# Two-layer hybrid of RWKV, latent attention and gated linear recurrence

A Trainium2 kernel in Tile, and a series of changes to it. Each change is traced through the code, then its result is given.

Each of two layers builds normalised features, runs RWKV and LRU branches and an eight-head attention, and writes their gated results to `yT_d`; a last loop multiplies `yT_d` by the output weights, applies the gate row and a layer norm, and stores `x1_d` or `x_out`. Sample attention is unrolled into 48 slots, three per unit of one head and 512 queries, and each slot runs the blocks "A0", scores, "G", "A1", "B", values, "C", sums, "S". `scores` writes exponentials to "pe" or "mxb" tiles, `values` accumulates weighted values in the one "pv" PSUM tile, and `sums` accumulates twice the exponential sum in a "rw" tile through `two`. Tiles of one tag share a fixed number of slots, tracked accesses order readers and writers, and `in_line` adds program order on the tensor, vector and scalar engines during the slots.

## The inputs

The reference program's inputs, by name, type and shape:

~~~text
x_prompt: float32 [1, 128, 1024]
x_sample: float32 [1, 1024, 1024]
state_rwkv: float32 [1, 2, 2, 4, 64, 64]
cache_mla_ckv: float32 [1, 2, 128, 128]
cache_mla_krope: float32 [1, 2, 128, 32]
state_lru: float32 [1, 2, 2, 256]
c: float32 [1, 1024]
c_ctx: float32 [1024]
w_mod: float32 [2, 1024, 3072]
b_mod: float32 [2, 3072]
w_in: float32 [2, 1024, 2464]
rw_w0: float32 [2, 2, 256]
rw_w1: float32 [2, 2, 1024, 64]
rw_w2: float32 [2, 2, 64, 256]
rw_a0: float32 [2, 2, 256]
rw_a1: float32 [2, 2, 1024, 64]
rw_a2: float32 [2, 2, 64, 256]
rw_kk: float32 [2, 256]
rw_ka: float32 [2, 256]
rw_rk: float32 [2, 4, 64]
rw_lnx_g: float32 [2, 256]
rw_lnx_b: float32 [2, 256]
mla_qnorm: float32 [2, 256]
mla_wuq: float32 [2, 256, 768]
mla_kvnorm: float32 [2, 128]
mla_wukv: float32 [2, 128, 1024]
lru_conv_w: float32 [2, 4, 256]
lru_conv_b: float32 [2, 256]
lru_wa: float32 [2, 2, 4, 64, 64]
lru_ba: float32 [2, 2, 256]
lru_wx: float32 [2, 2, 4, 64, 64]
lru_bx: float32 [2, 2, 256]
lru_lambda: float32 [2, 2, 256]
w_out: float32 [2, 1024, 1024]
ln_g: float32 [2, 1024]
ln_b: float32 [2, 1024]
~~~

## The kernel

This version passes the check below. Parts that the changes do not touch are left out, as marked.

~~~python
import math
from contextlib import ExitStack
import numpy as np
import concourse.bass as bass
import concourse.tile as tile
from concourse import bass_utils, mybir
from concourse._compat import with_exitstack
F32 = mybir.dt.float32
F32R = mybir.dt.float32r
AF = mybir.ActivationFunctionType
ALU = mybir.AluOpType
AX = mybir.AxisListType
ADD, SUB, MUL, POW, MAX = ALU.add, ALU.subtract, ALU.mult, ALU.pow, ALU.max
L = 2
D = 1024
NS = 1024
NP = 128
NT = NS + NP
NTILE = NT // 128
KT = D // 128
BLK = 384
NBLK = NT // BLK
NCH = NT // 64
H = 8
ALPHA = (2 * L) ** 0.25
LN_EPS = 1e-5
RMS_EPS = 1e-6
GN_EPS = 64e-5
SM_SCALE = 96 ** -0.5
LWS = -0.5 * math.exp(-0.5)
NKS = 128 + NS
CQ_AT = 6
ORDER = (8, 2, 3, 4, 5, 6, 1, 0, 7)
LRU_AT = 3
WUKV_AT = 13
RW_AT = {9: (8, 0,), 10: (7, 1,), 11: (6, 2,), 12: (5, 3,), 13: (4,)}
PROMPT_AT = ((1, 0), (9, 4))
XW = 1154
V_BM, V_W0, V_A0, V_KK, V_KA, V_RK, V_QN, V_KVN = 0, 24, 28, 32, 34, 36, 38, 40
V_CW, V_CB, V_BA, V_BX, V_LAM, V_H0, NV = 41, 49, 51, 55, 59, 63, 67
C_ID, C_MASK, C_RST, C_SEL, C_HALF, C_KCOS, C_KSIN, C_OM, C_BM, NC_ = 0, 128, 384, 640, 642, 644, 788, 932, 940, 944
FT_LW, FT_LA, FT_K, FT_R, FT_G, FT_XL, FT_GL, FT_GM, NFT = 0, 1, 2, 4, 6, 8, 10, 12, 16
@with_exitstack
def hybrid_kernel(ctx: ExitStack, tc: tile.TileContext, x_in, cT_in, kc_in, rope_in, vec_in,
# ... lines 45 to 49 left out
    PS = bass.MemoryType.PSUM
    cp = ctx.enter_context(tc.tile_pool(name="cp", bufs=1))
    sb = ctx.enter_context(tc.tile_pool(name="sb", bufs=1))
    dr = ctx.enter_context(tc.tile_pool(name="dr", bufs=1, space=bass.MemoryType.DRAM))
    pp = ctx.enter_context(tc.tile_pool(name="pp", bufs=1, space=PS))
    BUFS = {"t": 10, "rw2": 8, "q": 6, "pe": 4, "ls": 2, "ep": 4, "kp": 5, "mxb": 1, "sm": 6, "smr": 2, "abz": 2}
    WORDS = {"t": 3072, "rw2": 516, "ep": 256}
    uid = [0]
    def T(tag, shape, dt=F32, bufs=None):
        uid[0] += 1
        return sb.tile(shape, dt, name=f"{tag}_{uid[0]}", tag=tag, bufs=bufs or BUFS[tag])
    def shaped(v, shape):
        names = "abcdefg"[:len(shape) - 1]
        if len(names) == 1:
            return v
        return v.rearrange(f"p ({' '.join(names)}) -> p {' '.join(names)}", **dict(zip(names[:-1], shape[1:-1])))
    def W(tag, shape, dt=F32):
        n = int(np.prod(shape[1:]))
        return shaped(T(tag, [128, WORDS.get(tag, 512)], dt)[: shape[0], :n], shape)
    def cut(t, at, shape):
        return shaped(t[: shape[0], at:at + int(np.prod(shape[1:]))], shape)
    PB = {"a": 3, "b": 1, "pv": 1, "cx": 1, "rw": 1}
    def P(tag="a"):
        uid[0] += 1
        return pp.tile([128, 1024 if tag == "b" else 512], F32, name=f"ps_{tag}_{uid[0]}", tag=tag, bufs=PB[tag])
    dma = nc.sync.dma_start
    line = dict(on=False, last={})
    def in_line(ins):
        if line["on"]:
            e = ins.ins.engine
            if e in line["last"]:
                tc.add_manual_dep(ins.ins, line["last"][e].name, mybir.DependencyInfo(
                    mybir.DependencyClass.NoSync, mybir.DependencyReason.DATA), reason="order of the slots")
            line["last"][e] = ins.ins
        return ins
    class InLine:
        def __init__(self, eng):
            self.eng = eng
        def __getattr__(self, op):
            return lambda *a, **k: in_line(getattr(self.eng, op)(*a, **k))
    vec_, sca_ = InLine(nc.vector), InLine(nc.scalar)
    def mm(*a, **k):
        return in_line(nc.tensor.matmul(*a, **k))
    def transpose(*a):
        return in_line(nc.tensor.transpose(*a))
    act = sca_.activation
    vtt, vts, vstt = vec_.tensor_tensor, vec_.tensor_scalar, vec_.scalar_tensor_tensor
    gtt = nc.gpsimd.tensor_tensor
    def tap(name, ap, idx=None):
        if name in dbg:
            dma(dbg[name] if idx is None else dbg[name][idx], ap)
    kc = cp.tile([128, NC_], F32, name="kc")
# ... lines 102 to 111 left out
    nhalf = cp.tile([128, 1], F32, name="nhalf")
    vec_.memset(nhalf, -0.5)
    two = cp.tile([128, 64], F32, name="two")
    vec_.memset(two, 2.0)
    nid = cp.tile([128, 4], F32, name="nid")
    vec_.tensor_scalar(nid, ident[:, 96:100], -1.0, None, op0=MUL)
    def rsqrt(out, in_, n, eps, tag="sm"):
        t = T(tag, [128, 16])
        vec_.tensor_scalar(t[:, :n], in_, float(eps), None, op0=ADD)
        gtt(out, t[:, :n], nhalf.to_broadcast([128, n]), op=POW)
    cT = cp.tile([128, 2, KT], F32, name="cT")
    dma(cT, cT_in)
    cS = cp.tile([128, KT, 32], F32, name="cS")
# ... lines 125 to 129 left out
    def dram(shape, name, bufs=1):
        uid[0] += 1
        return dr.tile(shape, F32, name=f"{name}_{uid[0]}", tag=name, bufs=bufs)
    x1_d = dram([NT, D], "x1_d")
    def mm3(ps, pairs):
        n = len(pairs)
        for i_, (ah, al, bh, bl) in enumerate(pairs):
            mm(ps, lhsT=ah, rhs=bh, start=i_ == 0, stop=False)
            mm(ps, lhsT=ah, rhs=bl, start=False, stop=False)
            mm(ps, lhsT=al, rhs=bh, start=False, stop=i_ == n - 1)
    def load_split(dst_h, dst_l, src):
        n = src.shape[2]
        for o in range(0, n, 128):
            m = min(128, n - o)
            for k in range(0, KT, 4):
                raw = W("kp", [128, 4, m])
                dma(raw, src[:, k:k + 4, o:o + m])
                sca_.copy(dst_h[:, k:k + 4, o:o + m], raw)
                vtt(dst_l[:, k:k + 4, o:o + m], raw, dst_h[:, k:k + 4, o:o + m], op=SUB)
    def adaln_begin(l):
        vec = sb.tile([128, NV], F32, name=f"vec{l}", tag="vec", bufs=2)
        dma(vec, vec_in[l])
        modT = sb.tile([128, 16, 2], F32, name=f"modT{l}", tag="modT", bufs=2)
        return vec, modT, dram([2, D], "grow_d", 2)
    def ada_mod(ada, pm, m0, nj):
        vec, modT, _ = ada
        vtt(modT[:, m0:m0 + nj, :], pm[:, 0:2 * nj].rearrange("p (j s) -> p j s", s=2),
            vec[:, V_BM + m0:V_BM + m0 + nj, None].to_broadcast([128, nj, 2]), op=ADD)
    def ada_one(modT):
        vec_.tensor_scalar(modT[:, 8:16, :], modT[:, 8:16, :], 1.0, None, op0=ADD)
    def ada_mm(ps, cw, wm):
        kw = KT // len(wm)
        for k in range(KT):
            g = k % 4
            mm(ps[32 * g:32 * g + 32, :cw], lhsT=cS[:, k, :], rhs=wm[k // kw][:, k % kw, :], start=k < 4, stop=k >= 4)
        row = W("ep", [128, 256])
        vec_.tensor_copy(row[:, :cw], ps[:, :cw])
        return row
    def adaln_all(l, ada):
        for n in range(8):
            w = W("t", [128, KT, 256])
            dma(w, wmod_in[l, n])
            row = ada_mm(P("a"), 256, [w])
            pm = P("rw")
            for j in range(2):
                mm(pm[:, 2 * j:2 * j + 2], lhsT=row[:, 128 * j:128 * j + 128], rhs=sel, start=True, stop=True)
            ada_mod(ada, pm, 2 * n, 2)
        ada_one(ada[1])
    def adaln_piece(l, ada, n, half_):
        o = 128 * half_
        wm = [W("kp", [128, 4, 128]) for _ in range(2)]
        for i, w in enumerate(wm):
            dma(w, wmod_in[l, n, :, 4 * i:4 * i + 4, o:o + 128])
        row = ada_mm(P("a"), 128, wm)
        if n >= 8:
            br = row[0:2, 128:256]
            dma(br, bgate_in[l:l + 1, 256 * (n - 8) + o:256 * (n - 8) + o + 128].to_broadcast([2, 128]))
        row = row[:, 0:128]
        yield
        pm = P("a")
        if n < 8:
            mm(pm[:, 0:2], lhsT=row, rhs=sel, start=True, stop=True)
            ada_mod(ada, pm, 2 * n + half_, 1)
            if (n, half_) == (7, 1):
                ada_one(ada[1])
        else:
            mm(pm[0:2, 0:128], lhsT=sel, rhs=row, start=True, stop=True)
            gr = W("ep", [128, 128])
            vtt(gr[0:2], pm[0:2, 0:128], br, op=ADD)
            dma(ada[2][:, 256 * (n - 8) + o:256 * (n - 8) + o + 128], gr[0:2])
    def first_weights(l):
        wh, wl = W("t", [128, KT, 288], F32R), W("t", [128, KT, 288], F32R)
        load_split(wh, wl, wtk_in[l, :, :, 0:288])
        return wh, wl
    xs_, ufs = {}, {}
    def load_x(l, i, tag="rw2"):
        xs_[l, i] = [W(tag, [128, 512]) for _ in range(2)]
        for j in range(2):
            dma(xs_[l, i][j], (x_in if l == 0 else x1_d)[128 * i:128 * i + 128, 512 * j:512 * j + 512])
    def norm_x(l, i):
        st = T("sm", [128, 16])
        for j, xt in enumerate(xs_[l, i]):
            vec_.bn_stats(st[:, 6 * j:6 * j + 6], xt)
        mv = T("sm", [128, 16])
        vec_.bn_aggr(mv[:, 0:2], st[:, 0:12].rearrange("p (a b) -> p a b", a=2))
        rsqrt(mv[:, 2:3], mv[:, 1:2], 1, LN_EPS)
        for xt in xs_[l, i]:
            vts(xt, xt, mv[:, 0:1], mv[:, 2:3], op0=SUB, op1=MUL)
    def norm_u(l, modT, i, tag="rw2"):
        s = 0 if i < NS // 128 else 1
        for hf, xt in enumerate(xs_[l, i]):
            ps = P(("rw", "cx")[hf])
            for j in range(4):
                transpose(ps[:, 128 * j:128 * j + 128], xt[:, 128 * j:128 * j + 128], ident)
            uf = W(tag, [128, 4, 128])
            for j in range(4):
                k = 4 * hf + j
                act(uf[:, j, :], ps[:, 128 * j:128 * j + 128], AF.Identity, bias=modT[:, k, s:s + 1], scale=modT[:, 8 + k, s:s + 1])
            yield uf
    for i in ORDER[:2]:
        load_x(0, i)
        norm_x(0, i)
# ... lines 232 to 234 left out
    for l in range(layers):
        last = l == L - 1
        vec, modT, gate_row = ada
        def vc(base, i=0, n=1):
            return vec[:, base + i:base + i + n]
        hv = sb.tile([128, 24], F32, name=f"hv{l}", tag="hv", bufs=2)
# ... lines 241 to 246 left out
        sp = sb.tile([128, 24], F32, name=f"sp{l}", tag="sp", bufs=2)
# ... lines 248 to 264 left out
        def make_u(i):
            b, bt = divmod(i, 3)
            if b not in Ub:
                Ub[b] = W("t", [128, KT, BLK], F32R), W("t", [128, KT, BLK], F32R)
            cs = slice(128 * bt, 128 * bt + 128)
            for hf, uf in enumerate(ufs[l, i] if (l, i) in ufs else norm_u(l, modT, i)):
                hi = Ub[b][0][:, 4 * hf:4 * hf + 4, cs]
                vec_.tensor_copy(hi, uf)
                gtt(Ub[b][1][:, 4 * hf:4 * hf + 4, cs], uf, hi, op=SUB)
# ... lines 274 to 283 left out
        wcs = sb.tile([128, 2, NCH, 2], F32, name=f"wcs{l}", tag="wcs", bufs=1)
        w2 = sb.tile([128, 2, 256], F32, name=f"w2_{l}", tag="w2", bufs=1)
        dma(w2, w2_in[l])
        bon = sb.tile([128, NCH, 2], F32, name=f"bon{l}", tag="bon", bufs=1)
        wh, wl = w1
        ckvh = sb.tile([128, 1280], F32R, name=f"ckvh{l}", tag="ckvh", bufs=1)
        ckvl = sb.tile([128, 1280], F32R, name=f"ckvl{l}", tag="ckvl", bufs=1)
        kvrow = sb.tile([128, 128], F32, name=f"kvrow{l}", tag="kvrow", bufs=1)
# ... lines 292 to 296 left out
        def u_tile(i):
            h_, l_ = Ub[i // 3]
            cs = slice(128 * (i % 3), 128 * (i % 3) + 128)
            return [(h_[:, k, cs], l_[:, k, cs], wh[:, k, :], wl[:, k, :]) for k in range(KT)]
# ... lines 301 to 349 left out
            def qmm(o, tag):
                pq = P(tag)
                mm3(pq[:, :BLK], [(wq_h[:, k, o:o + 128], wq_l[:, k, o:o + 128], *cqs[b % 2][k]) for k in range(2)])
                return pq[:, :BLK]
# ... lines 354 to 400 left out
        lru_fin = sb.tile([128, 4], F32, name=f"lf{l}", tag="lf", bufs=1)
# ... lines 402 to 416 left out
        def lru_piece(f, p):
# ... lines 418 to 426 left out
            for e in range(2):
# ... lines 428 to 438 left out
                vstt(q_, q_, 1.0, tr, ADD, MUL)
                act(tr, pi[:, :n], AF.Tanh, bias=hv[:, 12 + ci:13 + ci], scale=0.5)
                vstt(tr, tr, 1.0, xc, ADD, MUL)
                ab.append((a_, tr, q_))
            for a_, b_, q_ in ab:
                act(q_, q_, AF.Sqrt, scale=-0.25)
            for e, (a_, b_, q_) in enumerate(ab):
                ci = 2 * e + f
                vtt(b_, b_, q_, op=MUL)
                h0 = 0.0 if p == 2 else vc(V_H0, ci) if p == 0 else st["h"][e][:, 511:512] if e == 0 else st["h"][e][:, 0:1]
                av, bv = (a_, b_) if e == 0 else (a_[:, ::-1], b_[:, ::-1])
# ... lines 450 to 454 left out
            if p == 2:
                vec_.tensor_copy(lru_fin[:, f:f + 1], h[0][:, n - 1:n])
                vec_.tensor_copy(lru_fin[:, 2 + f:3 + f], h[1][:, 0:1])
            for c0, hf, hb in ((NS, h[0], h[1]),) if p == 2 else ((0, st["h"][0], h[1]), (512, h[0], st["h"][1])):
                gl = W("rw2", [128, n])
                dma(gl, gate_d[2 + f, :, c0:c0 + n])
                vtt(hf, hf, hb, op=ADD)
                vstt(hf, hf, 0.5, gl, MUL, MUL)
                i0 = c0 // 128
                dma(yT_d[i0:i0 + n // 128, :, 6 + f, :].rearrange("i p t -> p i t"), hf.rearrange("p (i t) -> p i t", t=128))
        inv_d = dram([NTILE, 2, 2, 128], "inv_d")
        def rwkv_tile(i):
            D4 = [128, 2, 2, 128]
            fl = lambda t: t.rearrange("p d f t -> p (d f t)")
            rk, nkk = W("rw2", D4), W("mxb", [128, 2, 128])
            dma(rk, rk_d[i])
            r_, k_ = rk[:, 0], rk[:, 1]
            for eo in range(2):
                src = inv_d[i, 0, eo, 0:1]
                dma(nkk[64 * eo:64 * eo + 64], bass.AP(tensor=src.tensor, offset=src.offset, ap=[[0, 64], [256, 2], [1, 128]]))
            hid = W("ep", [128, 2, 128])
            dma(hid, hid_d[i])
            for f in range(2):
                vstt(nkk[:, f], k_[:, f], vc(V_KK, f), nkk[:, f], MUL, MUL)
            tw, ta = W("rw2", D4), W("rw2", D4)
            for d, tag in enumerate(("cx", "rw")):
                ps = shaped(P(tag), D4)
                rows = slice(64 * d, 64 * d + 64)
                for a in range(2):
                    for f in range(2):
                        mm(ps[:, a, f], lhsT=w2[rows, a, 128 * f:128 * f + 128], rhs=hid[rows, a], start=True, stop=True)
                for a, t_ in enumerate((tw, ta)):
                    for f in range(2):
                        b_ = 4 * a + 2 * d + f
                        act(t_[:, d, f], ps[:, a, f], AF.Tanh, bias=hv[:, b_:b_ + 1], scale=0.5)
            lw_, Lc = tw, W("rw2", D4)
            act(fl(lw_), fl(tw), AF.Copy, bias=LWS, scale=LWS)
            f1 = lambda t, d: t[:, d].rearrange("p f t -> p (f t)")
            vec_.tensor_tensor_scan(f1(Lc, 0), rst, f1(lw_, 0), 0.0, op0=MUL, op1=ADD)
            vec_.tensor_tensor_scan(f1(Lc, 1)[:, ::-1], rst, f1(lw_, 1)[:, ::-1], 0.0, op0=MUL, op1=ADD)
            q0, q1 = (0, 0) if i == NTILE - 1 else (2 + 2 * i, 16 - 2 * i)
            ch = lambda t: t.rearrange("p f (c t) -> p (f c) t", c=2)
            for d in range(2):
                zr, bk = W("abz", [128, 2, 2, 2, 64]), W("ls", [128, 2, 2, 2, 64])
                z, r, b, k = (t[:, :, :, x].rearrange("p f c t -> p (f c) t") for t in (zr, bk) for x in range(2))
                act(r, ch(Lc[:, d]), AF.Exp)
                act(b, ch(Lc[:, d]), AF.Exp, scale=-1.0)
                if d == 0:
                    sca_.copy(wcs[:, 0, q0:q0 + 2].rearrange("p q f -> p f q"), zr[:, :, :, 1, 63])
                else:
                    sca_.copy(wcs[:, 1, q1:q1 + 2].rearrange("p q f -> p f q"), zr[:, :, ::-1, 1, 0])
                at_, of_, end_ = (slice(1, 64), slice(0, 63), 0) if d == 0 else (slice(0, 63), slice(1, 64), 63)
                sca_.copy(z[:, :, end_], ch(nkk)[:, :, end_])
                vtt(z[:, :, at_], r[:, :, of_], ch(nkk)[:, :, at_], op=MUL)
                vtt(r, r, ch(r_), op=MUL)
                for f in range(2):
                    act(bk[:, f, :, 1], ta[:, d, f].rearrange("p (c t) -> p c t", c=2), AF.Identity, bias=omk[:, f:f + 1], scale=kah[:, f:f + 1])
                vtt(k, k, ch(k_), op=MUL)
                vtt(k, k, b, op=MUL)
                vstt(ta[:, d], ta[:, d], 1.0, nkk, ADD, MUL)
                vstt(b, ch(ta[:, d]), -0.5, b, MUL, MUL)
                for t_, t_d in ((zr, zr_d), (bk, bk_d)):
                    dma(t_d[d, i], t_)
        kt, ktp, wk, wv = [], [], [], []
        def split_wukv():
            for j, (tag, to) in enumerate((("kp", wk), ("q", wv))):
                to += [W(tag, [128, 512], F32R) for _ in range(2)]
                raw = W("kp", [128, 512])
                dma(raw, wukv_in[l, :, 512 * j:512 * j + 512])
                sca_.copy(to[0], raw)
                vtt(to[1], raw, to[0], op=SUB)
        def rope_keys():
            ktT = [T("t", [128, 3072]) for _ in range(2)]
            kt.extend(shaped(t_[:, 0:2 * NKS].bitcast(F32R), [128, 2, NKS]) for t_ in ktT)
            ktp.extend(t_[:, 2 * NKS:2 * NKS + 512].bitcast(F32R) for t_ in ktT)
            one = W("ls", [128, 512])
            vec_.memset(one[96:100], 1.0)
            ktz = [(k_[:, e], NKS) for k_ in kt for e in range(2)] + [(k_, 512) for k_ in ktp]
            for n_, (k_, n) in enumerate(ktz):
                nc.gpsimd.memset(k_[96:128, 0:n].bitcast(F32), 0.0)
                if n_ % 2 == 0:
                    for o in range(0, n, 384):
                        m = min(384, n - o)
                        nc.gpsimd.tensor_copy(k_[96:100, o:o + m], one[96:100, :m])
            for o, n, src in ((0, 128, krc_in[l]), (128, 512, krT_d[:, 128:640]), (640, 512, krT_d[:, 640:1152]), (NKS, 128, krT_d[:, NKS:NKS + 128])):
                raw = W("ep" if n < 512 else "pe", [128, n])
                dma(raw[64:96, :n], src)
                for b in range(2):
                    if o < NKS:
                        dh, dl, rr = kt[b][64:96, 0, o:o + n], kt[b][64:96, 1, o:o + n], raw[64:96, :n]
                    else:
                        dh, dl = (k_[64:96, 256 * b:256 * b + 256].rearrange("p (h t) -> p h t", h=2) for k_ in ktp)
                        rr = raw[64:96, None, :n].to_broadcast([32, 2, n])
                    sca_.copy(dh, rr)
                    vtt(dl, rr, dh, op=SUB)
        ada_todo = [(l, ada, n, h_) for n in range(8, 12) for h_ in range(2)] if l == 0 else []
        if l + 1 < layers:
# ... lines 552 to 556 left out
        order = [FT_XL, FT_XL + 1, FT_GL, FT_GL + 1, FT_K, FT_K + 1, FT_R, FT_R + 1, FT_LW, FT_LA, FT_G, FT_G + 1,
                 FT_GM, FT_GM + 1, FT_GM + 2, FT_GM + 3]
        def feature(n_, j):
            t, o = order[n_], 128 * ((n_ + 2) % 3)
            ps = P("a")
# ... lines 562 to 640 left out
        def val(i):
            return V0[:, i, :] if i < 6 else V1[:, 512 * (i - 6):512 * (i - 5)] if i < 9 else Vp
        def value(i):
            ps = P("a")
            ks = slice(128 * i, 128 * i + 128)
            mm3(ps, [(ckvh[:, ks], ckvl[:, ks], wv[0], wv[1])])
            (vec_.tensor_copy if i % 2 else sca_.copy)(val(i), ps)
        for i in range(9):
            value(i)
        lnx = sb.tile([128, 2, 2, 64], F32, name=f"lnx{l}", tag="lnx", bufs=1)
# ... lines 651 to 664 left out
        U_ = cut(s5, 1792, [128, 16, 16])
        X = cut(s5, 2048, [128, 16, 16])
        XO = cut(s5, 2304, [128, 16, 16])
# ... lines 668 to 679 left out
            def load(dst, src_d, p0, n):
                f_, b_ = fc[0] // 2, bc[0] // 2
                src = src_d[0, f_, p0:p0 + 1, 0, 0, 0, 0:1]
                dma(dst.rearrange("p d f s z t -> p d (f s z t)"),
                    bass.AP(tensor=src.tensor, offset=src.offset, ap=[[512, n], [128 * 512 * (NTILE + b_ - f_), 2], [1, 512]]))
# ... lines 685 to 687 left out
        def win_products(i, s):
# ... lines 689 to 700 left out
            for eo in range(2):
                K_ = half_(1 - eo)
# ... lines 703 to 708 left out
        def win_transposes(i):
# ... lines 710 to 712 left out
            for d, f in units:
                for s in range(2):
                    for z in range(2):
                        for eo in range(2):
                            R_ = half_(eo)
# ... lines 718 to 721 left out
        def inv_load(i):
            abz = wsets[i]["abz"]
            for eo in range(2):
                R_ = half_(eo)
                dst = N_d[0, 0, eo, 0:64, :]
                dma(bass.AP(tensor=dst.tensor, offset=dst.offset, ap=[[64, 64], [2 * 4160, 8], [1, 64]]),
                    abz[R_].rearrange("p d f s t -> p (d f s) t"))
            for d in range(2):
                src = N_d[d, 0, 0, 0:1, 0:1]
                dma(U_[96 * d:96 * d + 32], bass.AP(tensor=src.tensor, offset=src.offset, ap=[[1040, 32], [64, 16], [1, 16]]))
        def inv_blocks16():
            vec_.tensor_copy(flat(U_)[32:64], flat(U_)[96:128, ::-1])
            nc.gpsimd.memset(X[0:64], 0.0)
            nc.gpsimd.memset(flat(X)[0:64, ::17], 1.0)
            for t in range(15, 0, -1):
                n = 16 - t
                tv = tmp[0:64, 0:t * n].rearrange("p (a b) -> p a b", a=t)
                gtt(tv, U_[0:64, 0:t, t:t + 1].to_broadcast([64, t, n]), X[0:64, t:t + 1, t:16].to_broadcast([64, t, n]), op=MUL)
                gtt(X[0:64, 0:t, t:16], X[0:64, 0:t, t:16], tv, op=ADD)
# ... lines 741 to 753 left out
        def inv_blocks():
            for o, t_, ttt in ((1, BdT, vtt), (0, Bd, gtt)):
                ttt(t_.rearrange("p d a (b j) -> p (d a) b j", b=4), Bdc[:, o, :, None, :].to_broadcast([128, 8, 4, 16]),
                    bmask[:, None, :, None].to_broadcast([128, 8, 4, 16]), op=MUL)
# ... lines 758 to 772 left out
        def load_v(q):
            w, s = wsets[q // 2], q % 2
            f_, b_ = wins[q // 2][0][s], wins[q // 2][1][s]
            lo, hi = min(f_, b_), max(f_, b_)
            for sv in svs[q % 2]:
                for eo in range(2):
                    src = v_d[64 * lo:64 * lo + 1, eo]
                    dma(sv[half_(1 - eo), eo].rearrange("p d f v -> p d (f v)"),
                        bass.AP(tensor=src.tensor, offset=src.offset, ap=[[256, 64], [64 * 256 * (hi - lo), 2], [1, 128]]))
            steps[q] = w, s, *(sv if f_ < b_ else sv[:, :, ::-1] for sv in svs[q % 2])
        def set_state(q):
            ST, sv = state[q], steps[q][2]
            sca_.copy(sv[0:64, 0], ST[0:64])
            sca_.copy(sv[64:128, 1], ST[64:128])
        def new_state():
            return T("st", [128, 2, 2, 64], bufs=3)
        pX = P("cx")
        pR, pY = v4(pX[:, 0:256]), v4(pX[:, 256:512])
        def from_state(q, x, ps):
            w, s, sv, _ = steps[q]
            at = (s, 1 - s)
            for d, f in units:
                for eo in range(2):
                    mm(ps[half_(eo), d, f, :], lhsT=w["ezr"][:, eo, d, f, at[d], x, :], rhs=sv[:, eo, d, f, :], start=True, stop=True)
        def chain_in(q):
            from_state(q, 0, pR)
            from_state(q, 1, pY)
            rs = steps[q, "rs"] = T("rs", [128, 2, 2, 64], bufs=1)
            vec_.tensor_copy(rs, pR)
            ys = steps[q, "ys"] = T("ys", [128, 2, 2, 64], bufs=2)
            sca_.copy(ys, pY)
        def chain_solve(q):
            w, s, _, sc = steps[q]
            at, rs = (s, 1 - s), steps[q, "rs"]
            for d, f in units:
                for eo in range(2):
                    h_ = half_(eo)
                    mm(pR[h_, d, f, :], lhsT=w["tt"][h_, d, f, at[d], :], rhs=rs[h_, d, f, :], start=True, stop=True)
            vec_.tensor_copy(sc[0:64, 0], pR[0:64])
            sca_.copy(sc[64:128, 1], pR[64:128])
        def chain_state(q):
# ... lines 814 to 818 left out
            SN = new_state()
            vtt(SN, pR, state[q], op=ADD)
            vtt(SN, SN, wcs[:, :, q, :, None].to_broadcast([128, 2, 2, 64]), op=MUL)
            if q == 1:
                dma(st_out[l], SN)
                SN = STs
# ... lines 825 to 838 left out
        def group_norm(c0, n):
# ... lines 840 to 878 left out
            for eo in range(2):
                R_ = slice(64 * eo, 64 * eo + 64)
# ... lines 881 to 889 left out
        def keys(h, bs=range(3)):
            b = h % 2
            hs = slice(64 * h, 64 * h + 64)
            for o in (384 * j for j in bs):
                ps = P("a")
                mm3(ps[0:64, :384], [(wk[0][:, hs], wk[1][:, hs], ckvh[:, o:o + 384], ckvl[:, o:o + 384])])
                dh, dl = (kt[b][0:64, e, o:o + 384] for e in range(2))
                sca_.copy(dh, ps[0:64, :384])
                vtt(dl, ps[0:64, :384], dh, op=SUB)
        def prompt_keys(g):
            ps = P("a")
            for j in range(4):
                hs = slice(64 * (4 * g + j), 64 * (4 * g + j) + 64)
                mm3(ps[0:64, 128 * j:128 * j + 128], [(wk[0][:, hs], wk[1][:, hs], ckvh[:, NKS:], ckvl[:, NKS:])])
            sca_.copy(ktp[0][0:64], ps[0:64])
            vtt(ktp[1][0:64], ps[0:64], ktp[0][0:64], op=SUB)
# ... lines 906 to 909 left out
        def load_q(u):
            h, q0 = u["h"], u["q0"]
            qh, qo = u["qh"], u["qo"] = qs_[u["i"] % 3]
            ql = qo[0:96].bitcast(F32)
            qr = qr_d[128 * (h // 4):128 * (h // 4) + 128].rearrange("(m h) t -> m h t", h=4)
            if q0 < NS:
                dma(ql[0:64], qn_d[64 * h:64 * h + 64, q0:q0 + 512])
                dma(ql[64:96], qr[:, h % 4, q0:q0 + 512])
            else:
                dma(ql[0:64].rearrange("p (h t) -> p h t", h=4), qn_d[64 * h:64 * (h + 4), q0:].rearrange("(h p) t -> p h t", h=4))
                dma(ql[64:96].rearrange("p (h t) -> p h t", h=4), qr[:, :, q0:])
        def split_q(u):
            qh, qo = u["qh"], u["qo"]
            ql = qo[0:96].bitcast(F32)
            sca_.copy(qh[0:96], ql)
            gtt(qo[0:96], ql, qh[0:96], op=SUB)
            u["mx"], u["m1"] = T("sm", [128, 16]), T("sm", [128, 16])
        def max_q(u, qt):
            ps = P("b")
            for o in (0, 512):
                mm(ps[:, o:o + 512], lhsT=u["qh"][0:96, 128 * qt:128 * qt + 128], rhs=kt[u["h"] % 2][0:96, 0, o:o + 512], start=True, stop=True)
            vec_.tensor_reduce(u["mx"][:, qt:qt + 1], ps, axis=AX.X, op=MAX)
        def max_last(u):
            qh, mx, m1 = u["qh"], u["mx"], u["m1"]
            smp = u["q0"] < NS
            pn = u["pn"] = P("b")
            for qt in range(4):
                cs = slice(128 * qt, 128 * qt + 128)
                mm(pn[:, cs], lhsT=qh[0:96, cs], rhs=kt[u["h"] % 2][0:96, 0, 1024:NKS] if smp else ktp[0][0:96, cs], start=True, stop=True)
            vec_.tensor_reduce(mx[:, 4:8] if smp else m1[:, 0:4], pn[:, 0:512].rearrange("p (a b) -> p a b", a=4), axis=AX.X, op=MAX)
            if smp:
                vtt(m1[:, 0:4], mx[:, 0:4], mx[:, 4:8], op=MAX)
        def max_rows(u):
            pt = u["pn"][:, 512:640]
            mm(pt[96:100], lhsT=u["m1"][:, 0:4], rhs=ident, start=True, stop=True)
            for q_ in range(4):
                act(u["qh"][96:100, 128 * q_:128 * q_ + 128], pt[96:100], AF.Copy, scale=nid[96:100, q_:q_ + 1])
        def parts(u):
            if u["q0"] < NS:
                return [(256 * e, 64 * e, 0, 256) for e in range(2)]
            return [(128 * j, 64 * (j % 2), 128 * (j // 2), 128) for j in range(4)]
        def scores(u, j):
            h, qh, qo = u["h"], u["qh"], u["qo"]
            smp = u["q0"] < NS
            ks = slice(128 * j, 128 * j + 128)
            ps = P("a")
            for cs in [slice(0, 512)] if smp else [slice(128 * q_, 128 * q_ + 128) for q_ in range(4)]:
                kh, kl = (kt[h % 2][:, e, ks] if smp else ktp[e][:, cs] for e in range(2))
                mm3(ps[:, cs], [(kh, kl, qh[:, cs], qo[:, cs])])
            pe = W("mxb" if smp and (9 * u["i"] + j) % 5 == 4 else "pe", [128, 512])
            act(pe, ps, AF.Exp, scale=SM_SCALE)
            u["pe"].append((j, pe))
        def values(u):
            h, smp = u["h"], u["q0"] < NS
            end = NKS // 128 - 1 if smp else 0
            for j, pe in u["pe"]:
                if j == 0:
                    u["pv"] = P("pv")
                for t0, r, c, n in parts(u):
                    hh = h if smp else h + t0 // 128
                    mm(u["pv"][r:r + 64, c:c + n], lhsT=val(j if smp else 9)[:, 64 * hh:64 * hh + 64], rhs=pe[:, t0:t0 + n],
                       start=j == 0, stop=j == end)
                if j == end:
                    u["o"] = W("ep", [128, 256])
                    sca_.copy(u["o"], u["pv"][:, 0:256])
        def sums(u):
            end = NKS // 128 - 1 if u["q0"] < NS else 0
            for j, pe in u["pe"]:
                if j == 0:
                    u["sum"] = P("rw")
                for qt in range(4):
                    mm(u["sum"][32 * qt:32 * qt + 32, 0:128], lhsT=two[:, 0:32], rhs=pe[:, 128 * qt:128 * qt + 128],
                       start=j == 0, stop=j == end)
                if j == end:
                    ls = u["ls"] = W("ls", [128, 512])
                    sca_.copy(ls[:, 0:128], u["sum"][:, 0:128])
                    l_d = dram([4, 128], "l_d", 3)
                    dma(l_d, ls[0:128:32, 0:128])
                    u["lq"] = T("sm", [128, 16])
                    dma(u["lq"][:, 0:4], l_d.rearrange("q (a c) -> (q a) c", c=4))
            u["pe"] = []
        def finish(u):
            h, q0, ls, lq, o_ = u["h"], u["q0"], u["ls"], u["lq"], u["o"]
            smp = q0 < NS
            vec_.reciprocal(lq[:, 4:8], lq[:, 0:4])
            l_d = dram([4, 128], "l2_d", 3)
            dma(l_d.rearrange("q (a c) -> (q a) c", c=4), lq[:, 4:8])
            lr = ls[:, 128:384]
            for e in range(2):
                src = l_d[2 * e:2 * e + 1, 0:1] if smp else l_d[e:e + 1, 0:1]
                dma(lr[64 * e:64 * e + 64].rearrange("p (f t) -> p f t", f=2),
                    bass.AP(tensor=src.tensor, offset=src.offset, ap=[[0, 64], [128 if smp else 256, 2], [1, 128]]))
            gm = W("ep", [128, 256])
            r0 = 64 * (h % 2)
            if smp:
                for e in range(2):
                    dma(gm[64 * e:64 * e + 64], gate_d[4 + h // 2, r0:r0 + 64, q0 + 256 * e:q0 + 256 * e + 256])
            else:
                dma(gm.rearrange("p (f t) -> p f t", f=2), gate_d[4 + h // 2:6 + h // 2, :, NS:].rearrange("f p t -> p f t"))
            gtt(gm, gm, o_, op=MUL)
            u["gm"], u["lr"] = gm, lr
        def gate(u):
            h, q0, gm = u["h"], u["q0"], u["gm"]
            smp, r0 = q0 < NS, 64 * (h % 2)
            vtt(gm, gm, u["lr"], op=MUL)
            if smp:
                for e in range(2):
                    i0 = (q0 + 256 * e) // 128
                    dma(yT_d[i0:i0 + 2, r0:r0 + 64, 2 + h // 2, :].rearrange("i p t -> p i t"),
                        gm[64 * e:64 * e + 64].rearrange("p (i t) -> p i t", t=128))
            else:
                dma(yT_d[NTILE - 1, :, 2 + h // 2:4 + h // 2, :], gm.rearrange("p (f t) -> p f t", f=2))
        wo_h, wo_l, wo_raw, gb = [], [], {}, []
        def wo_load(x):
            if not wo_h:
                wo_h.extend(W("t", [128, 3, D], F32R) for _ in range(3))
                wo_l.extend(W("t", [128, 3, D], F32R) for _ in range(3))
            k, j = divmod(x, 2)
            wo_raw[x] = W("kp", [128, 512])
            dma(wo_raw[x], wout_in[l, 128 * k:128 * k + 128, 512 * j:512 * j + 512])
        def wo_split(x):
            k, j = divmod(x, 2)
            h_, l_ = (w_[k // 3][:, k % 3, 512 * j:512 * j + 512] for w_ in (wo_h, wo_l))
            sca_.copy(h_, wo_raw[x])
            vtt(l_, wo_raw[x], h_, op=SUB)
        def load_gates():
            for s, t_ in enumerate((wo_h[2], wo_l[2])):
                gb.append(t_[:, 2].bitcast(F32))
                dma(gb[s], gate_row[s:s + 1].to_broadcast([128, D]))
        us = [dict(h=h, q0=q0, pe=[]) for h in range(H) for q0 in (0, 512)]
        for i, u in enumerate(us):
            u["i"] = i
        nslot = 3 * len(us)
        todo = {}
        def at(slot, block, f, *a):
            todo.setdefault((slot, block), []).append((f, a))
        def run(slot, block):
            for f, a in todo.pop((slot, block), ()):
                f(*a)
        for i, u in enumerate(us):
            s0 = 3 * i
            if i % 2 == 0:
                at(s0 - 6, "C", keys, u["h"])
            at(s0 - 6, "A0", load_q, u)
            at(s0 - 5, "G", split_q, u)
            at(s0 - 4, "A1", max_q, u, 0)
            at(s0 - 3, "A0", max_q, u, 1)
            at(s0 - 3, "A1", max_q, u, 2)
            at(s0 - 2, "A0", max_q, u, 3)
            at(s0 - 2, "A1", max_last, u)
            at(s0 - 2, "S", max_rows, u)
            if s0 + 5 < nslot:
                at(s0 + 4, "G", finish, u)
                at(s0 + 5, "G", gate, u)
        for k_, todo_ in enumerate(ada_todo):
            ada_ = adaln_piece(*todo_)
            at(3 * k_ + 1, "S", next, ada_)
            at(3 * k_ + 2, "A1", next, ada_, None)
        ada_todo = []
        CH = 7
        for i in range(9):
            c = CH + 4 * i
            at(c - 11, "C", win_load, i)
            at(c - 10, "B", win_products, i, 0)
            at(c - 9, "B", win_products, i, 1)
            at(c - 9, "C", inv_load, i)
            at(c - 8, "B", win_transposes, i)
            at(c - 8, "C", inv_blocks16)
            at(c - 5, "A0", inv_store, i)
            at(c - 4, "G", inv_blocks)
# ... lines 1080 to 1090 left out
        for slot, c0 in ((8, 16), (24, 6), (26, 8), (28, 4), (30, 10), (32, 2), (34, 12), (36, 0), (37, 14)):
            gn = group_norm(c0, 2)
            for k_ in range(6):
                s_ = CH + slot + min(k_, 4)
                if s_ < nslot:
                    at(s_, "C" if k_ == 5 else "G", next, gn, None)
                else:
                    tail.append(gn)
        for x in range(2 * KT):
            s_ = nslot - 5 + 5 * x // (2 * KT)
            at(s_ - 1, "C", wo_load, x)
            at(s_, "G", wo_split, x)
        at(nslot - 1, "C", load_gates)
        with tc.high_priority(offset=tc.cur_priority - p_late):
            value(9)
            ups = [dict(h=4 * g, q0=NS, i=g, pe=[]) for g in range(2)]
            for u in ups:
                load_q(u)
                split_q(u)
            for g, u in enumerate(ups):
                prompt_keys(g)
                max_last(u)
                max_rows(u)
                scores(u, 0)
                values(u)
                sums(u)
                finish(u)
                gate(u)
            for slot in range(min(s for s, _ in todo), 0):
                for b in ("A0", "G", "A1", "B", "C", "S"):
                    run(slot, b)
        line.update(on=True, last={})
        for slot in range(nslot):
            u = us[slot // 3]
            run(slot, "A0")
            for j in range(3):
                scores(u, 3 * (slot % 3) + j)
            run(slot, "G")
            run(slot, "A1")
            run(slot, "B")
            values(u)
            run(slot, "C")
            sums(u)
            run(slot, "S")
        line["on"] = False
        finish(us[-1])
        gate(us[-1])
        for gn in tail:
            next(gn, None)
        assert not todo, todo
        lgb = W("t", [128, 2, D])
        dma(lgb[:, 0], lngb_in[l, 0:1].to_broadcast([128, D]))
        dma(lgb[:, 1], lngb_in[l, 1:2].to_broadcast([128, D]))
        for n_, i in enumerate(ORDER):
            if n_ == 2 and l + 1 < layers:
                w1 = first_weights(l + 1)
            if n_ == 6 and not last:
                load_x(l + 1, ORDER[0], "ls")
                norm_x(l + 1, ORDER[0])
                ufs[l + 1, ORDER[0]] = list(norm_u(l + 1, ada[1], ORDER[0], "abz"))
                load_x(l + 1, ORDER[1], "ls")
                norm_x(l + 1, ORDER[1])
            s = 0 if i < NS // 128 else 1
            yh, yl = [], []
            for j in range(2):
                early = n_ < 1
                yr = W("rw2" if early else "pe", [128, 4, 128])
                dma(yr, yT_d[i, :, 4 * j:4 * j + 4])
                h_, l_ = W("rw2" if early else "q", [128, 4, 128], F32R), W("kp", [128, 4, 128], F32R)
                sca_.copy(h_, yr)
                (vtt if early else gtt)(l_, yr, h_, op=SUB)
                yh.append(h_)
                yl.append(l_)
            end = last and n_ == NTILE - 1
            np_ = 2 if end else 1
            st = T("smr", [128, 2 * np_, 6])
            zt = []
            for j in range(2):
                js = slice(512 * j, 512 * j + 512)
                xt = W("rw2", [128, 512])
                dma(xt, (x_in if l == 0 else x1_d)[128 * i:128 * i + 128, js])
                ps = P("a")
                z = W("rw2", [128, 512])
                for o in range(0, 512, 512 // np_):
                    c_, w_ = slice(o, o + 512 // np_), slice(512 * j + o, 512 * j + o + 512 // np_)
                    mm3(ps[:, c_], [(yh[k // 4][:, k % 4], yl[k // 4][:, k % 4], wo_h[k // 3][:, k % 3, w_], wo_l[k // 3][:, k % 3, w_]) for k in range(KT)])
                    vtt(z[:, c_], ps[:, c_], gb[s][:, w_], op=MUL)
                    vstt(z[:, c_], xt[:, c_], ALPHA, z[:, c_], MUL, ADD)
                    vec_.bn_stats(st[:, np_ * j + o * np_ // 512], z[:, c_])
                zt.append(z)
            mv = T("sm", [128, 16])
            vec_.bn_aggr(mv[:, 0:2], st)
            rsqrt(mv[:, 2:3], mv[:, 1:2], 1, LN_EPS)
            vstt(mv[:, 3:4], mv[:, 0:1], -1.0, mv[:, 2:3], MUL, MUL)
            for j in range(2):
                js = slice(512 * j, 512 * j + 512)
                z = zt[j]
                if j or not end:
                    act(z, z, AF.Identity, bias=mv[:, 3:4], scale=mv[:, 2:3])
                else:
                    vts(z, z, mv[:, 0:1], mv[:, 2:3], op0=SUB, op1=MUL)
                (vtt if end and j else gtt)(z, z, lgb[:, 0, js], op=MUL)
                vtt(z, z, lgb[:, 1, js], op=ADD)
                dma((x_out if last else x1_d)[128 * i:128 * i + 128, js], z)
def _consts():
# ... lines 1196 to 1211 left out
    col = np.tile(np.arange(64), NS // 64).astype(np.float32)
# ... lines 1213 to 1222 left out
def _layout(x_prompt, x_sample, state_rwkv, cache_mla_ckv, cache_mla_krope, state_lru, c, c_ctx,
# ... lines 1224 to 1226 left out
    A = np.asarray
    C = np.ascontiguousarray
    kc, rope = _consts()
    vec = np.zeros((L, 128, NV), np.float32)
    def put(base, a):
        a = A(a)
        a = a.reshape(L, -1, 128)
        vec[:, :, base:base + a.shape[1]] = a.transpose(0, 2, 1)
# ... lines 1235 to 1270 left out
_NAMES = ["x", "cT", "kc", "rope", "vec", "bgate", "lnx", "lngb", "kvrow", "wmod", "wft", "wtk", "w2", "wuq",
          "wukv", "lruw", "wout", "st", "ckvc", "krc"]
_OUTS = [(NT, D), (L, 128, 2, 2, 64), (L, 128, 128), (L, 128, 32), (L, 128, 4)]
def kernel(**inputs):
# ... lines 1275 to 1277 left out
    for name, a in zip(_NAMES, _layout(**inputs)):
        arrays[f"in_{name}_dram"] = a
        args.append(nc.dram_tensor(f"in_{name}_dram", a.shape, mybir.dt.from_np(a.dtype), kind="ExternalInput").ap())
    for i, shape in enumerate(_OUTS):
        args.append(nc.dram_tensor(f"out_{i}_dram", shape, F32, kind="ExternalOutput").ap())
# ... lines 1283 to 1290 left out
~~~

## The check

Each version is built for the chip and then run in the instruction-level simulator with its race detector on. The run must end, and the outputs must be finite and agree with the reference within bounds. A version can fail by a data race (a PSUM bank conflict among them), a semaphore race, a deadlock, NaN or inf, wrong values, a read of memory that it has not written, or a refusal by the build. The simulator fills memory that was never written with NaN and refuses most reads of bytes that still belong to an earlier tile. Tile gives a tile its slot at its first write; tiles of one tag take their slots in the order in which the code first writes them, while other ready work may be reordered; a deadlock over slots is found when the kernel is built.

## Change 1, to the kernel above

~~~diff
--- before.py
+++ after.py
@@ -971,7 +971,7 @@
                        start=j == 0, stop=j == end)
                 if j == end:
                     u["o"] = W("ep", [128, 256])
-                    sca_.copy(u["o"], u["pv"][:, 0:256])
+                    act(u["o"], u["pv"][:, 0:256], AF.Copy, scale=1 / 64)
         def sums(u):
             end = NKS // 128 - 1 if u["q0"] < NS else 0
             for j, pe in u["pe"]:
@@ -981,37 +981,30 @@
                     mm(u["sum"][32 * qt:32 * qt + 32, 0:128], lhsT=two[:, 0:32], rhs=pe[:, 128 * qt:128 * qt + 128],
                        start=j == 0, stop=j == end)
                 if j == end:
-                    ls = u["ls"] = W("ls", [128, 512])
-                    sca_.copy(ls[:, 0:128], u["sum"][:, 0:128])
-                    l_d = dram([4, 128], "l_d", 3)
-                    dma(l_d, ls[0:128:32, 0:128])
-                    u["lq"] = T("sm", [128, 16])
-                    dma(u["lq"][:, 0:4], l_d.rearrange("q (a c) -> (q a) c", c=4))
+                    u["rl"] = W("ls", [128, 128])
+                    vec_.reciprocal(u["rl"], u["sum"][:, 0:128])
             u["pe"] = []
-        def finish(u):
-            h, q0, ls, lq, o_ = u["h"], u["q0"], u["ls"], u["lq"], u["o"]
-            smp = q0 < NS
-            vec_.reciprocal(lq[:, 4:8], lq[:, 0:4])
-            l_d = dram([4, 128], "l2_d", 3)
-            dma(l_d.rearrange("q (a c) -> (q a) c", c=4), lq[:, 4:8])
-            lr = ls[:, 128:384]
-            for e in range(2):
-                src = l_d[2 * e:2 * e + 1, 0:1] if smp else l_d[e:e + 1, 0:1]
-                dma(lr[64 * e:64 * e + 64].rearrange("p (f t) -> p f t", f=2),
-                    bass.AP(tensor=src.tensor, offset=src.offset, ap=[[0, 64], [128 if smp else 256, 2], [1, 128]]))
-            gm = W("ep", [128, 256])
+        def load_gate(u):
+            h, q0 = u["h"], u["q0"]
+            gm = u["gm"] = W("ep", [128, 256])
             r0 = 64 * (h % 2)
-            if smp:
+            if q0 < NS:
                 for e in range(2):
                     dma(gm[64 * e:64 * e + 64], gate_d[4 + h // 2, r0:r0 + 64, q0 + 256 * e:q0 + 256 * e + 256])
             else:
                 dma(gm.rearrange("p (f t) -> p f t", f=2), gate_d[4 + h // 2:6 + h // 2, :, NS:].rearrange("f p t -> p f t"))
-            gtt(gm, gm, o_, op=MUL)
-            u["gm"], u["lr"] = gm, lr
+        def finish(u):
+            ps = [P("a") for _ in range(2)]
+            for q_ in range(4):
+                r, c = (q_ // 2, q_ % 2) if u["q0"] < NS else (q_ % 2, q_ // 2)
+                R_ = slice(32 * q_, 32 * q_ + 32)
+                mm(ps[c][64 * r:64 * r + 64, 0:128], lhsT=two[R_], rhs=u["rl"][R_], start=True, stop=True)
+            for c in range(2):
+                vtt(u["o"][:, 128 * c:128 * c + 128], ps[c][:, 0:128], u["o"][:, 128 * c:128 * c + 128], op=MUL)
         def gate(u):
             h, q0, gm = u["h"], u["q0"], u["gm"]
             smp, r0 = q0 < NS, 64 * (h % 2)
-            vtt(gm, gm, u["lr"], op=MUL)
+            gtt(gm, gm, u["o"], op=MUL)
             if smp:
                 for e in range(2):
                     i0 = (q0 + 256 * e) // 128
@@ -1058,13 +1051,14 @@
             at(s0 - 2, "A0", max_q, u, 3)
             at(s0 - 2, "A1", max_last, u)
             at(s0 - 2, "S", max_rows, u)
-            if s0 + 5 < nslot:
-                at(s0 + 4, "G", finish, u)
-                at(s0 + 5, "G", gate, u)
+            at(s0 + 2, "G", load_gate, u)
+            if s0 + 4 < nslot:
+                at(s0 + 3, "C", finish, u)
+                at(s0 + 4, "G", gate, u)
         for k_, todo_ in enumerate(ada_todo):
             ada_ = adaln_piece(*todo_)
-            at(3 * k_ + 1, "S", next, ada_)
-            at(3 * k_ + 2, "A1", next, ada_, None)
+            at(5 * k_ // 2 + 1, "S", next, ada_)
+            at(5 * k_ // 2 + 2, "A1", next, ada_, None)
         ada_todo = []
         CH = 7
         for i in range(9):
@@ -1111,6 +1105,7 @@
                 prompt_keys(g)
                 max_last(u)
                 max_rows(u)
+                load_gate(u)
                 scores(u, 0)
                 values(u)
                 sums(u)
@@ -1133,11 +1128,18 @@
             sums(u)
             run(slot, "S")
         line["on"] = False
+        out_y = {}
+        def load_out(n_):
+            out_y[n_] = [W("pe" if n_ else "rw2", [128, 4, 128]) for _ in range(2)]
+            for j in range(2):
+                dma(out_y[n_][j], yT_d[ORDER[n_], :, 4 * j:4 * j + 4])
+        load_out(0)
         finish(us[-1])
         gate(us[-1])
         for gn in tail:
             next(gn, None)
         assert not todo, todo
+        load_out(1)
         lgb = W("t", [128, 2, D])
         dma(lgb[:, 0], lngb_in[l, 0:1].to_broadcast([128, D]))
         dma(lgb[:, 1], lngb_in[l, 1:2].to_broadcast([128, D]))
~~~

The change forms the softmax reciprocals on chip with `vec_.reciprocal` and spreads them with matmuls against `two` into two `P("a")` tiles, dropping the DRAM round trip and rescheduling `load_gate`, `finish` and `gate`. Two things are to be checked: whether the factors in `two`, the 32-row sums and `scale=1 / 64` multiply to the former normalisation, and whether the "ep", "ls" and "a" slots free in first-write order.

`sums` contracts the keys with `two[:, 0:32]`, all 2.0, so each of the 32 rows at `32 * qt` holds 2S and `u["rl"]` holds 1/(2S). `finish` contracts 32 equal rows with `two[R_]`: 32 · 2 · 1/(2S) = 32/S. Times values/64 this is values/(2S), the factor that `lr` carried. Quarter `q_` lands at row 64r and column 128c, where `parts` put it, for samples and for the prompt. Each `vtt` has one PSUM input, and the multiply in `gate` runs on GpSimd with SBUF tiles only.

`gm` takes an "ep" slot in "G" of s0+2 and `u["o"]` in that slot's `values`; `gate` ends both in "G" of s0+4, and the next pair starts at s0+5. An `adaln_piece` row and `gr` make four of four; rows start at slots 1, 3, 6, 8 and so on, and each ends one slot later, before the next starts. `u["rl"]` holds one of two "ls" slots. `finish` opens two of three "a" tiles, each freed by its own `vtt`. The unread `load_out` tiles take two of eight "rw2" and two of four "pe", with no reader to wait for.

Verdict: it passes the check.

Result: the version passed the check.

## Change 2, on top of change 1

~~~diff
--- before.py
+++ after.py
@@ -1144,6 +1144,8 @@
         dma(lgb[:, 0], lngb_in[l, 0:1].to_broadcast([128, D]))
         dma(lgb[:, 1], lngb_in[l, 1:2].to_broadcast([128, D]))
         for n_, i in enumerate(ORDER):
+            if n_ > 1:
+                load_out(n_)
             if n_ == 2 and l + 1 < layers:
                 w1 = first_weights(l + 1)
             if n_ == 6 and not last:
@@ -1156,8 +1158,7 @@
             yh, yl = [], []
             for j in range(2):
                 early = n_ < 1
-                yr = W("rw2" if early else "pe", [128, 4, 128])
-                dma(yr, yT_d[i, :, 4 * j:4 * j + 4])
+                yr = out_y[n_][j]
                 h_, l_ = W("rw2" if early else "q", [128, 4, 128], F32R), W("kp", [128, 4, 128], F32R)
                 sca_.copy(h_, yr)
                 (vtt if early else gtt)(l_, yr, h_, op=SUB)
~~~

The change makes the output loop take `yr` from the tiles in `out_y`, calling `load_out` at the top of each iteration after the second, in place of loading `yr` inside the loop. Two things are to be checked: whether `load_out(0)` and `load_out(1)` read `yT_d` rows whose writes all precede them, and whether the "rw2" and "pe" slots held by `out_y` free in first-write order.

Two `yT_d` writers follow `load_out(0)`: `gate(us[-1])`, head 7 with q0 = 512, which writes tiles 4 to 7, and the `tail` steps. A step goes to `tail` only where `CH + slot + min(k_, 4)` reaches 48, which is slot 37 with c0 = 14, chunks of tile 7. `load_out(0)` reads tile `ORDER[0]` = 8, whose prompt attention rows are written before slot 0 and whose c0 = 16 steps end in slot 19. `load_out(1)` reads tile 2: c0 = 4 ends in slot 39, and the last head's `gate` over it is in slot 46. Both read the same rows the loop formerly loaded.

Iteration 0 holds two `out_y` tiles, two `h_`, two `xt` and two `z`: eight "rw2" tiles for eight slots even if none frees early. `out_y[1]` holds two of four "pe" slots until iteration 1 splits it. Each later `load_out(n_)` adds two at the top of its own iteration, after the previous pair's last readers, the `sca_.copy` and `gtt`. Those readers need only "q" and "kp" slots, so the pairs free in order.

Verdict: it passes the check.

Result: the version passed the check.

## Change 3, to the kernel above

~~~diff
--- before.py
+++ after.py
@@ -971,7 +971,7 @@
                        start=j == 0, stop=j == end)
                 if j == end:
                     u["o"] = W("ep", [128, 256])
-                    sca_.copy(u["o"], u["pv"][:, 0:256])
+                    act(u["o"], u["pv"][:, 0:256], AF.Copy, scale=1 / 64)
         def sums(u):
             end = NKS // 128 - 1 if u["q0"] < NS else 0
             for j, pe in u["pe"]:
~~~

The change replaces the plain copy of `u["pv"]` into `u["o"]` with an `AF.Copy` activation that scales by 1/64. Two things are to be checked: whether the factors applied to `u["o"]` from `values` through `finish` and `gate` multiply to the softmax normalisation, and whether the activation reads `u["pv"]` only after the accumulation's last matmul.

`values` now stores pv/64 in `u["o"]`: by the Trainium skill's "ScalarE: Activation LUTs" page the activation gives func(scale · in + bias), and the function here is a copy. `sums` yields 2S through `two`, `vec_.reciprocal(lq[:, 4:8], lq[:, 0:4])` yields 1/(2S), and the broadcast into `lr` moves it unchanged. `finish` forms gate · pv/64 and `gate` multiplies by `lr`, so `gm` is gate · pv/(128S). The normalisation this kernel uses is gate · pv/(2S). No line after `values` multiplies by 64, so every attention element is 64 times too small.

The activation stands under `if j == end:`, after the loop over `parts(u)` whose matmuls carry `stop=j == end`. It reads the finished accumulation, and `act` goes through the same `InLine` wrapper as `sca_.copy`, so this order holds.

The shrunken product fills `yT_d` blocks 2 to 5, while the other blocks keep their scale. The output matmul adds them in wrong proportion, which the layer norm cannot undo, and `x1_d` passes the error to layer 1.

Verdict: it gives wrong values.

Result: the version gave wrong values.

~~~text
output 0 (1, 128, 1024): relative error 5.611e-01 (under 2e-2 is asked for); farthest at (0, 60, 146): -1.0472495555877686 for -6.116514682769775
output 1 (1, 1024, 1024): relative error 1.026e+00 (under 2e-2 is asked for); farthest at (0, 341, 722): -0.373106986284256 for 8.834449768066406
output 2 (1, 2, 2, 4, 64, 64): relative error 3.329e-01 (under 2e-2 is asked for); farthest at (0, 1, 1, 1, 3, 17): -6.635047435760498 for -2.5907068252563477
output 3 (1, 2, 128, 128): relative error 2.619e-01 (under 2e-2 is asked for); farthest at (0, 1, 77, 89): -0.6984032988548279 for 4.117295265197754
output 4 (1, 2, 128, 32): relative error 2.614e-01 (under 2e-2 is asked for); farthest at (0, 1, 54, 21): 2.0776922702789307 for 0.5255883932113647
[cut]
~~~

## Change 4, to the kernel above

~~~diff
--- before.py
+++ after.py
@@ -971,7 +971,7 @@
                        start=j == 0, stop=j == end)
                 if j == end:
                     u["o"] = W("ep", [128, 256])
-                    sca_.copy(u["o"], u["pv"][:, 0:256])
+                    act(u["o"], u["pv"][:, 0:256], AF.Copy, scale=1 / 64)
         def sums(u):
             end = NKS // 128 - 1 if u["q0"] < NS else 0
             for j, pe in u["pe"]:
@@ -1011,7 +1011,7 @@
         def gate(u):
             h, q0, gm = u["h"], u["q0"], u["gm"]
             smp, r0 = q0 < NS, 64 * (h % 2)
-            vtt(gm, gm, u["lr"], op=MUL)
+            gtt(gm, gm, u["o"], op=MUL)
             if smp:
                 for e in range(2):
                     i0 = (q0 + 256 * e) // 128
~~~

The change scales `u["o"]` by 1/64 as it leaves `u["pv"]`, and makes `gate` multiply `gm` by `u["o"]` on the GpSimd engine in place of `u["lr"]` on the vector engine. Two things are to be checked: whether `u["o"]` and the reciprocal sum each enter `gm` exactly once at the right scale, and whether the "ep" slot of `u["o"]` can stay held until `gate`.

`values` stores pv/64 in `u["o"]`. `finish` is unchanged: it multiplies `gm` by `o_`, which is the same tile, giving gate · pv/64, and it spreads 1/(2S) into `lr`. `gate` then multiplies by `u["o"]` a second time, so `gm` ends as gate · pv²/4096. The wanted value is gate · pv/(2S). No line reads `u["lr"]` any more, so the sum S that `sums` accumulated drops out. The 1/64 enters twice, and since the error depends on pv and S element by element, no constant scale would make the product agree.

`u["o"]` starts in `values` of slot s0+2 and is now read until "G" of s0+5. The next unit's tile starts in `values` of that same slot, after "G". With `gm`, an `adaln_piece` row and its `gr`, at most four of the four "ep" slots are held, so the slots do free.

The run therefore ends, with wrong numbers in `yT_d` blocks 2 to 5. The output projection spreads them over all columns, and layer 1 starts from a wrong `x1_d`.

Verdict: it gives wrong values.

Result: the version gave wrong values.

~~~text
output 0 (1, 128, 1024): relative error 5.674e-01 (under 2e-2 is asked for); farthest at (0, 60, 146): -0.9957325458526611 for -6.116514682769775
output 1 (1, 1024, 1024): relative error 1.037e+00 (under 2e-2 is asked for); farthest at (0, 341, 722): -0.2971440255641937 for 8.834449768066406
output 2 (1, 2, 2, 4, 64, 64): relative error 3.382e-01 (under 2e-2 is asked for); farthest at (0, 1, 1, 1, 3, 17): -6.699878692626953 for -2.5907068252563477
output 3 (1, 2, 128, 128): relative error 2.663e-01 (under 2e-2 is asked for); farthest at (0, 1, 77, 89): -0.8234474658966064 for 4.117295265197754
output 4 (1, 2, 128, 32): relative error 2.658e-01 (under 2e-2 is asked for); farthest at (0, 1, 54, 21): 2.0971639156341553 for 0.5255883932113647
[cut]
~~~

## Change 5, on top of change 2

~~~diff
--- before.py
+++ after.py
@@ -971,7 +971,7 @@
                        start=j == 0, stop=j == end)
                 if j == end:
                     u["o"] = W("ep", [128, 256])
-                    act(u["o"], u["pv"][:, 0:256], AF.Copy, scale=1 / 64)
+                    sca_.copy(u["o"], u["pv"][:, 0:256])
         def sums(u):
             end = NKS // 128 - 1 if u["q0"] < NS else 0
             for j, pe in u["pe"]:
~~~

The change replaces the `AF.Copy` activation with scale 1/64, which moves `u["pv"]` into `u["o"]`, with a plain `sca_.copy`. Two things are to be checked: whether `u["o"]` times the matmul of `two` and `u["rl"]` in `finish` equals the normalised attention output, and whether the copy keeps its place in the scalar engine's `in_line` order before `u["pv"]` is reused.

`u["rl"]` is the reciprocal of `u["sum"]`, which holds 2S because `two` is 2.0. In `finish`, each matmul contracts 32 equal rows of 1/(2S) with `two[R_]`: 32 · 2 · 1/(2S) = 32/S. `vtt` multiplies that into `u["o"]`, which is now the bare pv, so the result is 32 · pv/S. In the version it starts from, the 1/64 at the copy turned this into pv/(2S). `gate` only multiplies by `gm`, and no later line divides it by 64, so every attention element in `yT_d` blocks 2 to 5 is 64 times too large.

"pv" has one slot. The copy stands under `if j == end:` in `values` of slot s0+2, and the next unit's first matmul into a new `P("pv")` comes in `values` of s0+3. `sca_` and `act` use the same `InLine(nc.scalar)`, so the copy keeps its place.

The oversized attention swamps the RWKV and LRU blocks in the output matmul. The layer norm rescales the whole sum, leaves its proportions wrong, and hands them to layer 1 through `x1_d`.

Verdict: it gives wrong values.

Result: the version gave wrong values.

~~~text
output 0 (1, 128, 1024): relative error 1.389e+00 (under 2e-2 is asked for); farthest at (0, 60, 169): -6.796622276306152 for 4.826351642608643
output 1 (1, 1024, 1024): relative error 1.295e+00 (under 2e-2 is asked for); farthest at (0, 341, 722): -9.865788459777832 for 8.834449768066406
output 2 (1, 2, 2, 4, 64, 64): relative error 8.706e-01 (under 2e-2 is asked for); farthest at (0, 1, 1, 3, 1, 41): 1.9652957916259766 for -7.802554130554199
output 3 (1, 2, 128, 128): relative error 7.480e-01 (under 2e-2 is asked for); farthest at (0, 1, 63, 21): 11.11667251586914 for -1.6082011461257935
output 4 (1, 2, 128, 32): relative error 7.625e-01 (under 2e-2 is asked for); farthest at (0, 1, 88, 4): 2.036515235900879 for -1.8996901512145996
[cut]
~~~

## Change 6, to the kernel above

~~~diff
--- before.py
+++ after.py
@@ -195,7 +195,7 @@
         else:
             mm(pm[0:2, 0:128], lhsT=sel, rhs=row, start=True, stop=True)
             gr = W("ep", [128, 128])
-            vtt(gr[0:2], pm[0:2, 0:128], br, op=ADD)
+            vec_.tensor_copy(gr[0:2], pm[0:2, 0:128])
             dma(ada[2][:, 256 * (n - 8) + o:256 * (n - 8) + o + 128], gr[0:2])
     def first_weights(l):
         wh, wl = W("t", [128, KT, 288], F32R), W("t", [128, KT, 288], F32R)
@@ -488,7 +488,7 @@
                         b_ = 4 * a + 2 * d + f
                         act(t_[:, d, f], ps[:, a, f], AF.Tanh, bias=hv[:, b_:b_ + 1], scale=0.5)
             lw_, Lc = tw, W("rw2", D4)
-            act(fl(lw_), fl(tw), AF.Copy, bias=LWS, scale=LWS)
+            vec_.tensor_scalar(fl(lw_), fl(tw), LWS, LWS, op0=MUL, op1=ADD)
             f1 = lambda t, d: t[:, d].rearrange("p f t -> p (f t)")
             vec_.tensor_tensor_scan(f1(Lc, 0), rst, f1(lw_, 0), 0.0, op0=MUL, op1=ADD)
             vec_.tensor_tensor_scan(f1(Lc, 1)[:, ::-1], rst, f1(lw_, 1)[:, ::-1], 0.0, op0=MUL, op1=ADD)
@@ -497,6 +497,8 @@
             for d in range(2):
                 zr, bk = W("abz", [128, 2, 2, 2, 64]), W("ls", [128, 2, 2, 2, 64])
                 z, r, b, k = (t[:, :, :, x].rearrange("p f c t -> p (f c) t") for t in (zr, bk) for x in range(2))
+                gtt(z, ch(Lc[:, d]), ch(lw_[:, d]), op=SUB)
+                act(z, z, AF.Exp)
                 act(r, ch(Lc[:, d]), AF.Exp)
                 act(b, ch(Lc[:, d]), AF.Exp, scale=-1.0)
                 if d == 0:
~~~

The change copies `pm` into `gr` without adding `br`, moves the `lw_` affine to the vector engine, and writes the exponential of `Lc` minus `lw_` into `z`. Two things are to be checked: whether the gate row reaching `ada[2]` contains every term the reference has, and whether `z` holds its intended product at every position when `zr` goes to `zr_d`.

For n >= 8, `adaln_piece` loads a `bgate_in` slice into `br`, which is `row[0:2, 128:256]`, and multiplies the other half of `row` by `sel` into `pm`. The removed `vtt` was the only reader of `br`. `gr` is now the projection alone. Pieces 8 to 11 with two halves of 128 cover all 1024 columns of `ada[2]`, and no printed line adds the bias elsewhere. `load_gates` broadcasts these rows into `gb`, and the output loop multiplies every `ps` by `gb[s]`. The branch sum thus enters the residual with a gate short of its bias, in both row groups.

The moved affine still forms `LWS` · `tw` + `LWS`. The new exponential in `z` has no reader: for d = 0 the later copy writes position 0 and `vtt` writes 1 to 63, and for d = 1 they write 63 and 0 to 62. All 64 positions are replaced before `dma(t_d[d, i], t_)`, so this place holds.

The missing bias alone decides: `x1_d` is wrong, and layer 1's outputs and states with it.

Verdict: it gives wrong values.

Result: the version gave wrong values.

~~~text
output 0 (1, 128, 1024): relative error 1.343e-01 (under 2e-2 is asked for); farthest at (0, 102, 40): 2.365079164505005 for 0.009372584521770477
output 1 (1, 1024, 1024): relative error 2.793e-01 (under 2e-2 is asked for); farthest at (0, 20, 42): -3.445932388305664 for 1.9875746965408325
output 2 (1, 2, 2, 4, 64, 64): relative error 2.831e-02 (under 2e-2 is asked for); farthest at (0, 1, 0, 0, 31, 21): -2.827693223953247 for -3.108757972717285
output 3 (1, 2, 128, 128): relative error 2.150e-02 (under 2e-2 is asked for); farthest at (0, 1, 56, 102): -1.3498339653015137 for -1.7608458995819092
output 4 (1, 2, 128, 32): relative error 2.171e-02 (under 2e-2 is asked for); farthest at (0, 1, 109, 21): -0.5072382688522339 for -0.6386315822601318
[cut]
~~~
